# Modulated block: two feed-forward layers around attention and state-space mixing

A Trainium2 kernel in Tile, and a series of changes to it. Each change is traced through the code, then its result is given.

Most weights arrive by DMA in `raw` tiles; the layer weights are split into `w_hi` and `w_lo` and multiplied as three matmuls, as in `mm3`; `nextq` hands the split pieces out in one fixed order. Modulation vectors 2 to 8 are accumulated on VectorE in `acc` tiles and finished by short PE jobs that wait in `pe_fill` until `fill()` pops them. In the mixing stage sixteen gate projections run on PE, each followed by a `Tanh` into `gt`, while `events` places scan, attention and `gelu` work between them. `gt` reuses the `ssm_G0` and `ssm_G1` slots of `ssm["G"]`, which `s_mm` reads, and every PSUM bank is a tag with one slot. Tile orders engines by tile accesses and slot releases; inside `tc.manual_schedule(engines={E_.PE})` the PE instructions also keep the order of the code.

## The inputs

The reference program's inputs, by name, type and shape:

~~~text
x: float32 [1, 256, 1024]
c: float32 [1, 1024]
w_ada: float32 [1, 1024, 9216]
b_ada: float32 [1, 9216]
norm_ffn1: float32 [1, 1024]
w_ffn1_in: float32 [1, 1024, 5632]
w_ffn1_out: float32 [1, 2816, 1024]
norm_mix: float32 [1, 1024]
w_in: float32 [1, 1024, 4096]
lam_re: float32 [1, 32, 64]
lam_im: float32 [1, 32, 64]
log_dt: float32 [1, 32]
ssm_b_re: float32 [1, 32, 64, 16]
ssm_b_im: float32 [1, 32, 64, 16]
ssm_c_re: float32 [1, 32, 16, 64]
ssm_c_im: float32 [1, 32, 16, 64]
ssm_d: float32 [1, 512]
w_glu: float32 [1, 512, 512]
b_glu: float32 [1, 512]
w_br_att: float32 [1, 512, 1024]
w_br_ssm: float32 [1, 512, 1024]
w_out: float32 [1, 1024, 1024]
norm_ffn2: float32 [1, 1024]
w_ffn2_in: float32 [1, 1024, 5632]
w_ffn2_out: float32 [1, 2816, 1024]
norm_final: float32 [1024]
~~~

## The kernel

This version passes the check below. Parts that the changes do not touch are left out, as marked.

~~~python
import math
from collections import deque
from contextlib import ExitStack
import concourse.bass as bass
import concourse.tile as tile
from concourse import mybir
from concourse._compat import with_exitstack
from concourse.masks import make_identity
F32 = mybir.dt.float32
F32R = mybir.dt.float32r
I32 = mybir.dt.int32
AF = mybir.ActivationFunctionType
ALU = mybir.AluOpType
S = 256
D = 1024
FF = 2816
KD = D // 128
NPAIR = FF // 256
HEADS = 8
SCALE = 0.125
EPS = 1e-6
MAGIC = 12582912.0
NC4 = S // 4
NRAW = 4
LATE = 6
NSPLIT = 5
AHEAD = 4
FILL_DELAY = 4
PUMP = 1
MIX_ADA = (0, 0, 1, 1, 1, 1, 1, 1, 1, 1, 1, 1, 1, 1)
HOLD = 3
RAWS = 2
KTILES = 7
WARM = (10, 0, 2, 2, 4)
HOOKS = ((3, 6, 7, 9), (6, 9, 10, 11))
ORDERED = 2
E_ = mybir.EngineType
MAN = None
STREAMED = ("h_hi", "h_lo", "big0", "big1", "ssm_L", "ssm_Pr", "ssm_Pi")
FILL = (
    ("ones", "cols0", "ada0", "ada1", "ada2", "ada3", "ada4"),
    ("ident", "cols", "ada5", "ada6", "ada7", "ada8", "dq", "ldt"),
    ("sel", "hbglu", "dt", "mag", "ang", "si", "co", "a_r", "a_i"),
    ("rows1", "nf") + tuple(f"scr{i}" for i in range(7)),
)
PAD0 = 384
PADW = 32
WN = 128
@with_exitstack
def kernel_body(ctx, tc, T, out):
    nc = tc.nc
    parts = {}
    def part(name):
        parts[name] = ctx.enter_context(tc.tile_pool(name=name, bufs=1))
        return parts[name]
    part("const")
    place = {}
    for i in range(5):
        for t in (STREAMED if i == 0 else ()) + (f"a{i}",):
            place[t] = f"str{i}"
        for t in FILL[i] if i < 4 else ():
            place[t] = f"fill{i}"
    part("str0").tile([128, PAD0 // 4], F32, name="pad0")
# ... lines 64 to 68 left out
    part("wts").tile([128, PADW // 4], F32, name="padw")
    place.update(w_hi="wts", w_lo="wts")
    pool = part("pool")
    class Const:
        def tile(self, shape, dt, name):
            return parts[place.get(name, "const")].tile(shape, dt, name=name)
    const = Const()
    psum = ctx.enter_context(tc.tile_pool(name="psum", bufs=1, space=bass.MemoryType.PSUM))
    def bank(i):
        return psum.tile([128, 512], F32, tag=f"bank{i}", name=f"bank{i}")
    def sb(tag, shape, dt=F32, bufs=1, name=None):
        return parts[place.get(tag, "pool")].tile(shape, dt, tag=tag, name=name or tag, bufs=bufs)
    x, w_ada, w_in = T["x"], T["w_ada"][0], T["w_in"][0]
    NFF = FF // 128
    raw_items = []
    quanta = []
    def add_unit(view, srcs, halves):
        raw_items.append(("w", view, srcs))
        for f in halves:
            quanta.append((len(raw_items) - 1, f))
    def in_unit(w, c0):
        add_unit(
            [KD, 256], [(slice(None), w[:, c0:c0 + 256].rearrange("(k p) c -> p k c", p=128))],
            [lambda r: r[:, :, 0:128], lambda r: r[:, :, 128:256]],
        )
    def two_unit(w, c0, c1):
        add_unit(
            [KD, 256],
            [(slice(128 * i, 128 * i + 128), w[:, c:c + 128].rearrange("(k p) c -> p k c", p=128))
             for i, c in enumerate((c0, c1))],
            [lambda r: r[:, :, 0:128], lambda r: r[:, :, 128:256]],
        )
    def row_unit(w, k0):
        add_unit(
            [2, D], [(slice(None), w[k0 * 128:(k0 + 2) * 128, :].rearrange("(k p) c -> p k c", p=128))],
            [lambda r: r[:, 0:1, :], lambda r: r[:, 1:2, :]],
        )
    def ada_unit(v, j):
        raw_items.append(("a", [2, D], [(
            slice(None),
            w_ada[j * 256:(j + 1) * 256, v * D:(v + 1) * D].rearrange("(k p) c -> p k c", p=128),
        )], v, j))
    def ada_block(b):
        raw_items.append(("b", [KD, 256], [
            (slice(128 * n, 128 * n + 128),
             w_ada[:, v * D + b * 128:v * D + (b + 1) * 128].rearrange("(k p) c -> p k c", p=128))
            for n, v in enumerate((1, 0))
        ]))
    def ffn_plan(first):
        if first:
            pairs = [(first,)] + [(j, j + 1) for j in range(first + 1, NFF, 2)]
            outs = [2, 2, 4] + [2] * (len(pairs) - 3)
        else:
            pairs = [(j, j + 1) for j in range(0, NFF, 2)]
            outs = [0] + [2] * (len(pairs) - 1)
        plan, o = [], 0
        for p, n in zip(pairs, outs):
            plan.append(("in", p))
            for _ in range(min(n, NFF - HOLD - o)):
                plan.append(("out", o))
                o += 1
        while o < NFF - HOLD:
            plan.append(("out", o))
            o += 1
        return plan
    def ffn_units(w_gu, w_down, first, spread):
        spread = deque(spread)
        units = []
        if first:
            fc = first * 128
            for kb in range(KD):
                ada_block(kb)
                src = w_gu[kb * 128:(kb + 1) * 128, :].rearrange("p (g f) -> p g f", g=2)[:, :, 0:fc]
                raw_items.append(("s", kb, src))
                for n in range(2):
                    quanta.append((len(raw_items) - 1, lambda r, n=n: r[n]))
        for kind, a in ffn_plan(first) + [("out", o) for o in range(NFF - HOLD, NFF)]:
            if kind == "in":
                if len(a) == 2:
                    units.append(lambda a=a: in_unit(w_gu, a[0] * 128))
                    units.append(lambda a=a: in_unit(w_gu, FF + a[0] * 128))
                else:
                    units.append(lambda a=a: two_unit(w_gu, a[0] * 128, FF + a[0] * 128))
            elif a % 2 == 0:
                units.append(lambda a=a: row_unit(w_down, a))
        total, put, room = len(spread), 0, len(units) - 5
        for n, u in enumerate(units):
            u()
            while put < total and put * room < total * (n + 1):
                ada_unit(*spread.popleft())
                put += 1
    ffn_units(T["w_ffn1_in"][0], T["w_ffn1_out"][0], KTILES, [(v, j) for v in (2, 4, 3) for j in range(4)])
    mix_ada = deque((v, j) for v in (5, 7, 6) for j in range(4))
    def mix_sprinkle(n=1):
        for _ in range(n):
            if mix_ada:
                ada_unit(*mix_ada.popleft())
    def quarter_units(w, n):
        for j in range(n):
            add_unit(
                [4, 512], [(slice(None), w[:, j * 512:(j + 1) * 512].rearrange("(k p) c -> p k c", p=128))],
                [lambda r: r[:, :, 0:256], lambda r: r[:, :, 256:512]],
            )
    def v_units():
        for j in range(2):
            add_unit(
                [4, 512], [(slice(None), w_in[j * 512:(j + 1) * 512, 1024:1536].rearrange("(k p) c -> p k c", p=128))],
                [lambda r: r[:, 0:2, :], lambda r: r[:, 2:4, :]],
            )
    for n, c0 in enumerate((0, 256, 512, 768, 1536, 1792)):
        if n == 4:
            v_units()
        in_unit(w_in, c0)
        mix_sprinkle(MIX_ADA[n])
    for j in range(8):
        in_unit(w_in, 2048 + 256 * j)
        mix_sprinkle(MIX_ADA[6 + j])
    quarter_units(T["w_glu"][0], 1)
    quarter_units(T["w_br_att"][0], 2)
    quarter_units(T["w_br_ssm"][0], 2)
    for j in range(4):
        row_unit(T["w_out"][0], 2 * j)
    assert not mix_ada
    ffn_units(T["w_ffn2_in"][0], T["w_ffn2_out"][0], 0, [(8, j) for j in range(4)])
    state = {"loaded": 0, "split": 0, "q": 0, "bank": 3}
    done = set()
    raw_tiles = {}
    split_tiles = {}
    acc = {}
    pe_fill = deque()
    held = {}
    def load():
        while state["loaded"] < len(raw_items):
            i = state["loaded"]
            item = raw_items[i]
            own = item[0] == "s"
            ring = held.setdefault(own, [])
            size = 4 if own else NRAW
            if len(ring) >= size and ring[-size] not in done:
                break
            ring.append(i)
            if own:
                slot, src = item[1] % 4, item[2]
                fc = src.shape[2]
                if slot < 2:
                    r = [sb(f"a{1 + 2 * slot + n}", [128, 1, fc]) for n in range(2)]
                    for n in range(2):
                        nc.sync.dma_start(out=r[n], in_=src[:, n:n + 1, :])
                else:
                    g = sb(f"ssm_G{slot - 2}", [128, 2, fc])
                    nc.sync.dma_start(out=g, in_=src)
                    r = [g[:, n:n + 1, :] for n in range(2)]
            else:
                a, b = item[1]
                r = sb("raw", [128, 2048], bufs=NRAW)[:, 0:a * b].rearrange("p (a b) -> p a b", a=a)
                for cs, src in item[2]:
                    nc.sync.dma_start(out=r[:, :, cs], in_=src)
            raw_tiles[i] = r
            state["loaded"] += 1
    def consume_ada(i):
        v, j = raw_items[i][3:]
        r = raw_tiles.pop(i)
        if j == 0:
            acc[v] = sb("acc", [128, D], bufs=2)
        a = acc[v]
        for k in range(2):
            cs = csil[:, 2 * j + k, 0:1]
            if j == 0 and k == 0:
                nc.vector.tensor_scalar(a, r[:, k, :], cs, None, op0=ALU.mult)
            else:
                nc.vector.scalar_tensor_tensor(out=a, in0=r[:, k, :], scalar=cs, in1=a, op0=ALU.mult, op1=ALU.add)
        if j == 3:
            ada_done(v)
    def finish(i):
        done.add(i)
        load()
    def run_ada(i):
        while i < len(raw_items) and raw_items[i][0] == "a" and i not in done:
            consume_ada(i)
            finish(i)
            i += 1
    def split_hi(k):
        i, view = quanta[k]
        r = view(raw_tiles[i])
        a, b = r.shape[1:]
        hi = sb("w_hi", [128, 1024], F32R, bufs=NSPLIT)[:, 0:a * b].rearrange("p (a b) -> p a b", a=a)
        nc.scalar.copy(hi, r)
        state["split"] += 1
        return k, r, hi
    def split_lo(k, r, hi):
        i = quanta[k][0]
        a, b = r.shape[1:]
        lo = sb("w_lo", [128, 1024], F32R, bufs=NSPLIT)[:, 0:a * b].rearrange("p (a b) -> p a b", a=a)
# ... lines 262 to 267 left out
    def ensure_split(q):
        while state["split"] <= min(q, len(quanta) - 1) and quanta[state["split"]][0] in raw_tiles:
            split_lo(*split_hi(state["split"]))
    def fill(force=False):
        if pe_fill and (force or pe_fill[0][0] <= state["q"]):
            pe_fill.popleft()[1]()
    def nextq(ahead=AHEAD):
        q = state["q"]
        state["q"] += 1
        ensure_split(q + ahead)
        assert q in split_tiles
        return split_tiles.pop(q)
    def mm3(o, st, mv, first, last):
        nc.tensor.matmul(o, st[0], mv[0], start=first, stop=False)
        nc.tensor.matmul(o, st[0], mv[1], start=False, stop=False)
        nc.tensor.matmul(o, st[1], mv[0], start=False, stop=last)
    rows = [const.tile([n, 128], F32, name=f"rows{i}") for i, n in enumerate((8, 80, 56))]
# ... lines 285 to 291 left out
    def small_loads():
        r0 = 0
        for nm in ("lam_re", "lam_im"):
            nc.gpsimd.dma_start(out=rows[2][r0:r0 + 16, :], in_=T[nm][0].rearrange("(i g) p -> i (g p)", g=2))
            r0 += 16
        for nm, n in (("norm_mix", 8), ("norm_ffn2", 8), ("ssm_d", 4), ("b_glu", 4)):
            nc.gpsimd.dma_start(out=rows[2][r0:r0 + n, :], in_=T[nm].rearrange("o (k p) -> (o k) p", p=128))
            r0 += n
        nc.gpsimd.dma_start(out=ldt2, in_=T["log_dt"].rearrange("o (i g) -> (o g) i", g=2))
    ones = const.tile([128, 128], F32, name="ones")
    nc.vector.memset(ones, 1.0)
    one1 = ones[:, 0:1]
    mhalf = const.tile([128, 2], F32, name="mhalf")
    nc.vector.memset(mhalf, -0.5)
    ident = const.tile([128, 128], F32, name="ident")
    make_identity(nc, ident)
    csil = const.tile([128, KD, 32], F32, name="csil")
    nc.gpsimd.memset(csil, 0.0)
    xT = const.tile([128, KD, S], F32, name="xT")
    ldt2 = const.tile([2, 16], F32, name="ldt2")
    sel = const.tile([2, 2, 64], F32, name="sel")
    cols0 = const.tile([128, 80], F32, name="cols0")
    cols = const.tile([128, 56], F32, name="cols")
    bada = cols0[:, 0:72].rearrange("p (v k) -> p v k", k=KD)
    ldt = const.tile([128, 16], F32, name="ldt")
    norm_cols = {1: cols0[:, 72:80], 4: cols[:, 32:40], 7: cols[:, 40:48]}
    hbglu = const.tile([128, 4], F32, name="hbglu")
    dq = const.tile([128, 16], F32, name="dq")
    lam_r, lam_i = cols[:, 0:16], cols[:, 16:32]
    def small_inputs():
        p = bank(7)
        nc.tensor.transpose(p[:, 0:56], rows[2], ident[0:56, 0:56])
        nc.tensor.matmul(p[:, 64:80], sel.rearrange("k a b -> k (a b)"), ldt2, start=True, stop=True)
        nc.vector.tensor_copy(cols, p[:, 0:56])
        nc.vector.tensor_copy(ldt, p[:, 64:80])
        nc.vector.tensor_scalar(hbglu, cols[:, 52:56], 0.5, None, op0=ALU.mult)
        dv = dq.rearrange("p (j n) -> p j n", n=4)
        for n in range(4):
            nc.scalar.copy(dv[96:128, :, n], cols[32 * n:32 * n + 32, 48:52])
    ada = {v: const.tile([128, KD], F32, name=f"ada{v}") for v in range(9)}
    def ada_cols(v, p, ks):
        o, b, g = ada[v][:, ks], bada[:, v, ks], norm_cols[v][:, ks] if v in norm_cols else None
        if len(p.shape) == 3:
            o, b, g = (z if z is None else z.rearrange("p (q n) -> p q n", n=2) for z in (o, b, g))
        if v in norm_cols:
            nc.vector.scalar_tensor_tensor(out=o, in0=p, scalar=1.0, in1=b, op0=ALU.add, op1=ALU.add)
            nc.vector.tensor_tensor(out=o, in0=o, in1=g, op=ALU.mult)
        else:
            nc.vector.tensor_tensor(out=o, in0=p, in1=b, op=ALU.add)
            if v % 3 == 2:
                nc.vector.tensor_scalar(o, o, 0.5, None, op0=ALU.mult)
    def spacer():
        p = bank(state["bank"])
        nc.tensor.transpose(p[:, 0:8], rows[0], ident[0:8, 0:8])
    def ada_done(v):
        a = acc.pop(v)
        def sums():
            p = bank(state["bank"])
            for q in range(4):
                nc.tensor.matmul(
                    p[32 * q:32 * q + 32, 0:256], ones[:, 0:32], a[:, q * 256:(q + 1) * 256], start=True, stop=True,
                    tile_position=(0, 32 * q),
                )
            rs = sb("ada_rows", [128, 256])
            nc.scalar.copy(rs, p[:, 0:256])
            pe_fill.appendleft((state["q"] + 1, lambda: turn_rows(rs)))
        def turn_rows(rs):
            p = bank(state["bank"])
            for n in range(2):
                nc.tensor.transpose(p[:, n * 128:n * 128 + 128], rs[:, n * 128:(n + 1) * 128], ident)
            ada_cols(v, p[:, 0:256].rearrange("p (n q c) -> p q n c", n=2, q=4)[:, :, :, 0], slice(0, KD))
            pe_fill.append((state["q"] + 2, spacer))
        pe_fill.append((state["q"] + FILL_DELAY, sums))
    block_sb = {}
    def ada_block_mm(b):
        i = 2 * b
        r = raw_tiles.pop(i)
        p = bank(7)
        for k in range(KD):
            q = 32 * (k % 4)
            nc.tensor.matmul(
                p[q:q + 32, 0:256], csil[:, k, :], r[:, k, :], start=(k < 4), stop=(k >= 4), tile_position=(0, q)
            )
        finish(i)
        a = sb("acc", [128, 256], bufs=2)
        nc.scalar.copy(a, p[:, 0:256])
        block_sb[b] = a
    def ada_block_cols(b):
        a = block_sb.pop(b)
        p = bank(7)
        for n in range(2):
            nc.tensor.matmul(p[:, n:n + 1], a[:, n * 128:(n + 1) * 128], one1, start=True, stop=True)
        ks = slice(b, b + 1)
        ada_cols(1, p[:, 0:1], ks)
        ada_cols(0, p[:, 1:2], ks)
    def rstd_of(sums):
        r = sb("rstd", [128, 4], bufs=2)
        nc.vector.tensor_scalar(r[:, 0:2], sums, 1.0 / D, EPS, op0=ALU.mult, op1=ALU.add)
        nc.gpsimd.tensor_tensor(out=r[:, 2:4], in0=r[:, 0:2], in1=mhalf, op=ALU.pow)
        return r[:, 2:4]
    def rstd_rows(r, p):
        dg = sb("diag", [128, S])
        nc.vector.tensor_tensor(
            out=dg.rearrange("p (t c) -> p t c", t=2), in0=ident.unsqueeze(1).to_broadcast([128, 2, 128]),
            in1=r.unsqueeze(2).to_broadcast([128, 2, 128]), op=ALU.mult,
        )
        nc.tensor.matmul(p[:, 0:S], ones, dg, start=True, stop=True)
        return p[:, 0:S]
    def new_h():
        return sb("h_hi", [128, KD, S], F32R), sb("h_lo", [128, KD, S], F32R)
    def make_h(h, l, rb, ks):
        A, B = ada[3 * l + 1], ada[3 * l]
        pend = []
        def low():
            k, t = pend.pop(0)
            nc.vector.scalar_tensor_tensor(
                out=h[1][:, k, :], in0=t, scalar=B[:, k:k + 1], in1=h[0][:, k, :].bitcast(F32),
                op0=ALU.add, op1=ALU.subtract,
            )
# ... lines 411 to 421 left out
    def hk(h, k):
        return h[0][:, k, :], h[1][:, k, :]
    def tile_b(o, w, h, nk, c0=0):
        hi, lo = w
        for k in range(nk):
            mm3(o, (hi[:, k, c0:c0 + 128], lo[:, k, c0:c0 + 128]), hk(h, k), k == 0, k == nk - 1)
    def out_banks():
        bs = [bank(4 + j) for j in range(4)]
        return [bs[j // 2][:, (j % 2) * S:(j % 2) * S + S] for j in range(KD)]
    def proj_mm(ob, w, a, j, first, last):
        mm3_o = ob[j]
        wj = (w[0][:, 0, j * 128:(j + 1) * 128], w[1][:, 0, j * 128:(j + 1) * 128])
        nc.tensor.matmul(mm3_o, wj[0], a[0], start=first and j % 2 == 0, stop=False)
        nc.tensor.matmul(mm3_o, wj[0], a[1], start=False, stop=False)
        nc.tensor.matmul(mm3_o, wj[1], a[0], start=False, stop=last and j % 2 == 1)
# ... lines 437 to 441 left out
        def add():
            for j in js:
                nc.vector.scalar_tensor_tensor(
                    out=xT[:, j, :], in0=ob[j], scalar=gate[:, j:j + 1], in1=xT[:, j, :], op0=ALU.mult, op1=ALU.add
                )
        return add
    def add_to(o, a):
        nc.vector.tensor_tensor(out=o, in0=o, in1=a, op=ALU.add)
    def square(g, sq):
        nc.scalar.activation(sq, xT[:, 2 * g:2 * g + 2, :], AF.Square)
    def token_sums(p, parts, first=True, last=True):
        for n, z in enumerate(parts):
            for t in range(2):
                nc.tensor.matmul(
                    p[:, t:t + 1], z[:, t * 128:(t + 1) * 128], one1, start=(first and n == 0 and t == 0),
                    stop=(last and n == len(parts) - 1 and t == 1),
                )
        return p[:, 0:2]
# ... lines 460 to 495 left out
    XW = S + 2
    def raw_rows(l, first_tag):
        A, B = ada[3 * l + 1], ada[3 * l]
# ... lines 499 to 506 left out
        def each(g):
            for n in range(2):
                j = 2 * g + n
                hi, lo = xg[g][:, n, 0, 0:S], xg[g][:, n, 1, 0:S]
                nc.scalar.activation(hi, xT[:, j, :], AF.Copy, scale=A[:, j:j + 1])
                stt(lo, xT[:, j, :], A[:, j:j + 1], hi.bitcast(F32), ALU.mult, ALU.subtract)
        return xg, each
    def raw_pair(xg, bs, ahead=AHEAD, mid=None, late=None):
        w = [nextq(ahead)]
        if mid:
# ... lines 517 to 525 left out
    def act_tile(g):
        return sb(f"a{g % 5}", [128, 2, 2, S], F32R)
    def ffn_evac(dst, pg, pu, f):
        hi, lo = dst[:, :, 0, :], dst[:, :, 1, :]
        nc.scalar.activation(f, pg, AF.Silu)
        nc.vector.tensor_tensor(out=f, in0=f, in1=pu, op=ALU.mult)
        nc.scalar.copy(hi, f)
        nc.vector.tensor_tensor(out=lo, in0=f, in1=hi.bitcast(F32), op=ALU.subtract)
    def evac_tile(g):
        return sb(("silu", "act_f")[g % 2], [128, 2, S])
    def ffn(h, gate, first, step, each, prepare=None, raw=None, final=False):
        acts = {}
        ng = 0 if first else 4
# ... lines 539 to 612 left out
    def small(name, shape=P16):
        return const.tile(list(shape), F32, name=name)
    scr_n = iter(range(1000))
    def tt(o, a, b, op):
        nc.vector.tensor_tensor(out=o, in0=a, in1=b, op=op)
    def stt(o, a, s, b, op0, op1):
        nc.vector.scalar_tensor_tensor(out=o, in0=a, scalar=s, in1=b, op0=op0, op1=op1)
    def ts1(o, a, s0, op0, s1=None, op1=None):
        if op1 is None:
            nc.vector.tensor_scalar(o, a, s0, None, op0=op0)
        else:
            nc.vector.tensor_scalar(o, a, s0, s1, op0=op0, op1=op1)
    def scratch(n):
        return [const.tile(P16, F32, name=f"scr{next(scr_n)}") for _ in range(n)]
# ... lines 627 to 649 left out
    PI_A = 3.140625
    PI_B = 0.0009670257568359375
    PI_C = 6.277114152908325e-07
# ... lines 653 to 684 left out
    def together(*gens):
        gens = list(gens)
        while gens:
            for g in list(gens):
                if next(g, gens) is gens:
                    gens.remove(g)
                else:
                    yield
# ... lines 693 to 702 left out
    def csq(o_r, o_i, a_r, a_i):
        t, = scratch(1)
        tt(t, a_i, a_i, ALU.mult)
        stt(o_i, a_r, 2.0, a_i, ALU.mult, ALU.mult)
        tt(o_r, a_r, a_r, ALU.mult)
        tt(o_r, o_r, t, ALU.subtract)
# ... lines 709 to 713 left out
    def ssm_loads():
        for i, nm in enumerate(("ssm_b_re", "ssm_b_im")):
            nc.sync.dma_start(out=b_raw[i], in_=T[nm][0].rearrange("(i g) p c -> (g p) i c", g=2))
        for i, nm in enumerate(("ssm_c_re", "ssm_c_im")):
            nc.sync.dma_start(out=c_raw[i][:, :, 0, :], in_=T[nm][0].rearrange("(j g) c p -> (g c) j p", g=8))
            nc.gpsimd.tensor_copy(c_raw[i][:, :, 1, :], c_raw[i][:, :, 0, :])
    def bc(a, n):
        return a.unsqueeze(2).to_broadcast([128, 16, n])
    Gp = [sb(f"big{i}", [128, 16, 4, 2, 16]) for i in range(2)]
    def ssm_prep():
# ... lines 724 to 755 left out
        R = sb("ssm_R", [128, 16, NC4])
        yield
        yield
        nc.scalar.copy(R, bc(mag, NC4))
        nc.gpsimd.memset(R[:, :, 0:1], 0.0)
        ssm["R"] = R
        yield
        pw = pcs
        def place(dst, tau, srcs):
            for d, s in zip(dst, srcs):
                for g in range(2):
                    nc.scalar.copy(d[64 * g:64 * g + 64, :, tau, g, :], s[64 * g:64 * g + 64])
# ... lines 768 to 774 left out
            yield
        yield
        place(Gp, 0, cur)
        prep_ok[0] = False
        yield
        yield
        yield
        Cc = pcs[1]
        for i in range(2):
            p = bank(2)
            for j in range(4):
                nc.tensor.transpose(
                    p[:, j * 128:(j + 1) * 128], c_raw[i][:, j].rearrange("p a b -> p (a b)"), ident
                )
            pv = p.rearrange("p (i g c) -> p i g c", g=2, c=16)
            for g in range(2):
                rs = slice(64 * g, 64 * g + 64)
                for d in (Cc[i][rs], Cm[i][rs, :, g, :]):
                    nc.scalar.activation(d, pv[rs, :, g, :], AF.Copy, scale=-1.0 if i else 1.0)
            yield
        G = [sb(f"ssm_G{i}", [128, 16, 128]) for i in range(2)]
        for i in range(2):
            for q in range(4):
                p = bank(2)
                for n in range(4):
                    nc.tensor.transpose(
                        p[:, n * 128:(n + 1) * 128],
                        Gp[i][:, 4 * q + n].rearrange("p t g c -> p (t g c)"), ident,
                    )
                nc.scalar.copy(
                    G[i][:, 4 * q:4 * q + 4, :].rearrange("p a b -> p (a b)"), p
                )
                yield
        ssm["G"] = G
        p = bank(2)
        for j in range(4):
            for n in range(2):
                for q in range(4):
                    nc.tensor.matmul(
                        p[32 * q:32 * q + 32, j * 128:(j + 1) * 128],
                        Cm[n][:, 4 * j + q].rearrange("p g c -> p (g c)"),
# ... lines 816 to 823 left out
        for j in range(4):
            nc.tensor.transpose(p[:, j * 128:(j + 1) * 128], kt[:, j * 128:(j + 1) * 128], ident)
        yield
        L = ssm_L
        pq = p.rearrange("p (i c) -> p i c", c=32)
        k0 = sb("ssm_U", [128, 16, 32])
        hi = slice(96, 128)
        tt(k0[hi], ident[hi, 96:128].unsqueeze(1).to_broadcast([32, 16, 32]),
           dq[hi].unsqueeze(2).to_broadcast([32, 16, 32]), ALU.mult)
        tt(k0[hi], k0[hi], pq[hi], ALU.add)
        for t0 in range(4):
            rs = slice(32 * t0, 32 * t0 + 32)
            for t1 in range(t0, 4):
                s = 3 - (t1 - t0)
                src = k0[hi] if s == 3 else pq[32 * s:32 * s + 32]
                nc.scalar.copy(L[rs, :, t1, :], src)
        ssm["L"] = L
        yield
        H = [sb(f"big{i}", [128, 16, 4, 2, 16]) for i in range(2)]
# ... lines 843 to 864 left out
        E = [(si, co)]
# ... lines 866 to 887 left out
    dist = const.tile([128, S], F32, name="dist")
    def attn_consts():
        di = sb("h_t", [128, S], I32, bufs=3)
        nc.gpsimd.iota(di, pattern=[[-1, S]], base=128, channel_multiplier=1)
        nc.vector.tensor_copy(dist, di)
        nc.gpsimd.affine_select(
            out=dist, in_=dist, compare_op=ALU.is_ge, fill=1.0e32, base=128,
            pattern=[[-1, S]], channel_multiplier=1,
        )
    def prepare(kb, i):
        at = HOOKS[kb == 1]
        if i == at[0]:
# ... lines 900 to 912 left out
    def warm(n):
        for _ in range(n):
            nc.tensor.matmul(warm_p[:, 0:WN], ones, ones[:, 0:1].to_broadcast([128, WN]), start=True, stop=True)
    warm(WARM[0])
    nc.scalar.activation(const.tile([128, 1], F32, name="act0"), one1, AF.Silu)
# ... lines 918 to 920 left out
    ss = const.tile([128, 2], F32, name="ss0")
    xb = [bank(j) for j in range(4)]
    def x_copy(j, engine):
        engine(xT[:, 2 * j:2 * j + 2, :].rearrange("p a b -> p (a b)"), xb[j])
# ... lines 925 to 960 left out
    def step1():
        fill()
        pump(PUMP)
    def pump(n, early=False):
        for _ in range(n):
            if prep_ok[0] or not early:
                next(prep, None)
    xg = []
    def raw_start(l, first_tag):
        g, f = raw_rows(l, first_tag)
        xg[:] = g
        return f
    def scaled(o, p, rb, bias, c):
        nc.vector.tensor_tensor(out=o, in0=p[:, 0:S], in1=rb, op=ALU.mult)
        nc.vector.tensor_copy(bias[:, c:c + 1], p[:, S:S + 1])
    def norm_pair(total, b, bs):
        rb, p = sb("at_bias", [128, S]), bank(b)
        r = rstd_of(token_sums(p, total()))
        dg = sb("diag", [128, S])
        def mid():
            nc.vector.tensor_tensor(
                out=dg.rearrange("p (t c) -> p t c", t=2), in0=ident.unsqueeze(1).to_broadcast([128, 2, 128]),
                in1=r.unsqueeze(2).to_broadcast([128, 2, 128]), op=ALU.mult,
            )
        def late():
            nc.tensor.matmul(p[:, 256:512], ones, dg, start=True, stop=True)
            nc.scalar.copy(rb, p[:, 256:512])
# ... lines 988 to 994 left out
    raw_pair(xg, pairs[0], 2)
    rb = norm_pair(total, 2, pairs[1])
    for _ in prep:
        pass
    kT = sb("kT", [128, 4, S])
    attn_consts()
    def raw_evac(n):
        for c in range(2):
            j = 2 * n + c
            t = sb("act_f", [128, 2, S])[:, c, :]
            scaled(t, pairs[n][c], rb, qb, j)
            nc.scalar.activation((qT, kT)[j // 4][:, j % 4, :], t, AF.Identity, bias=qb[:, j:j + 1])
    raw_evac(0)
    raw_pair(xg, pairs[2])
    raw_evac(1)
    pairs.append([bank(0), bank(1)])
    raw_pair(xg, pairs[3])
    raw_evac(2)
# ... lines 1013 to 1017 left out
    for q in range(4):
        w = nextq()
        for kk in range(2):
            k = 2 * q + kk
            for t in range(2):
                ts = slice(t * 128, (t + 1) * 128)
                mm3(vb[t], (h[0][:, k, ts], h[1][:, k, ts]), (w[0][:, kk, :], w[1][:, kk, :]), k == 0, k == KD - 1)
    for t in range(2):
        nc.scalar.copy(vt[t], vb[t])
    S_b = {}
    def s_mm(f):
        S_b[f] = (bank(2), bank(3))
        for i in range(8):
            for n in range(2):
                nc.tensor.matmul(
                    S_b[f][n][:, i * 64:(i + 1) * 64], ssm["G"][n][:, 8 * f + i, :],
                    U[:, 8 * f + i, 0:NC4], start=True, stop=True,
                )
    pe_fill.appendleft((0, spacer))
    gates = ExitStack()
    gates.enter_context(tc.manual_schedule(engines={E_.PE}))
    U = sb("ssm_U", [128, 16, NC4 + 1])
    nc.gpsimd.memset(U[:, :, 0:1], 0.0)
    for j in range(4):
        p = bank(4 + j)[:, 0:S]
        tile_b(p, nextq(), h, KD)
        fill()
        pv = p.rearrange("p (c t) -> p t c", t=4)
        for n in range(4):
            for t in range(4):
                o = U[32 * t:32 * t + 32, 4 * j + n, 1:NC4 + 1]
                i_ = pv[32 * n:32 * n + 32, t, :]
                if t < 2:
                    nc.scalar.copy(o, i_)
                else:
                    nc.vector.tensor_copy(o, i_)
        if j == 2:
            s_mm(0)
    Xs = {}
    scan_b = []
    def scan(f):
        Pr, Pi = (t[:, 8 * f:8 * f + 8, :] for t in ssm["P"])
        Rf = ssm["R"][:, 8 * f:8 * f + 8, :].rearrange("p a b -> p (a b)")
        sr, si = (b.rearrange("p (a b) -> p a b", a=8) for b in S_b[f])
        shp = [128, 8, NC4]
        ac = sb(f"a{f}", [128, 2] + shp[1:])
        a, c = ac[:, 0], ac[:, 1]
        if f == 0:
            scan_b.append(sb("a3", [128, 2] + shp[1:]))
        b = scan_b[0][:, f]
        flat = lambda z: z.rearrange("p a b -> p (a b)")
        tt(a, Pr, sr, ALU.mult)
        tt(b, Pi, si, ALU.mult)
        tt(a, a, b, ALU.add)
        tt(c, Pr, si, ALU.mult)
        tt(b, Pi, sr, ALU.mult)
        tt(c, c, b, ALU.subtract)
        yield
        z = sb("a2", [128, 2] + shp[1:])
        zr, zi = z[:, 0], z[:, 1]
        nc.vector.tensor_tensor_scan(out=flat(zr), data0=Rf, data1=flat(a), initial=0.0, op0=ALU.mult, op1=ALU.add)
        nc.vector.tensor_tensor_scan(out=flat(zi), data0=Rf, data1=flat(c), initial=0.0, op0=ALU.mult, op1=ALU.add)
        xr, xi = a, c
        tt(xr, Pr, zr, ALU.mult)
        yield
        tt(b, Pi, zi, ALU.mult)
        tt(xr, xr, b, ALU.subtract)
        tt(xi, Pr, zi, ALU.mult)
        tt(b, Pi, zr, ALU.mult)
        tt(xi, xi, b, ALU.add)
        Xs[f] = (xr, xi)
        yield
    Y_b = {}
    def y_mm(f, m):
        if m == 0:
            Y_b[f] = bank(2 + f)
        jj, t = divmod(m, 4)
        o = Y_b[f][:, jj * S + t * NC4:jj * S + (t + 1) * NC4]
        for y in range(3):
            for n in range(4):
                i = 4 * jj + n
                ii = 8 * f + i
                if y < 2:
                    st, mv = ssm["H"][y][:, ii, t].rearrange("p g c -> p (g c)"), Xs[f][y][:, i, :]
                else:
                    st, mv = ssm["L"][:, ii, t, :], U[:, ii, 1:NC4 + 1]
                nc.tensor.matmul(
                    o[32 * n:32 * n + 32], st, mv, start=(y == 0), stop=(y == 2), tile_position=(0, 32 * n)
                )
    yg = {}
    def gelu(f):
        if f == 0:
            yt = sb("a2", [128, 4, S])
            yg.update({j: yt[:, j, :] for j in range(4)})
        for j in range(2):
            nc.scalar.activation(
                yg[2 * f + j].rearrange("p (c t) -> p t c", t=4),
                Y_b[f][:, j * S:(j + 1) * S].rearrange("p (t c) -> p t c", t=4), AF.Gelu_apprx_tanh,
            )
    at_s = []
    sc_b = {}
    pn = {}
    ya = []
    pv_b = {}
    def qk_mm(j):
        for i in range(2):
            sc_b[2 * j + i] = bank(6 * i)
        for c, r in ((slice(0, 128), slice(0, 128)), (slice(128, 384), slice(128, 256))):
            for i in range(2):
                o = 64 * i
                nc.tensor.matmul(
                    sc_b[2 * j + i][:, c], qT[o:o + 64, j, r], kT[o:o + 64, j, 0:r.stop], start=True, stop=True
                )
    def softmax(hd):
        p = sc_b.pop(hd)
        bt = sb("at_bias", [128, S])
        nc.scalar.mul(bt, dist, -(2.0 ** -(hd + 1)) / SCALE)
        if not at_s:
            at_s.append(sb("a4", [128, 2, 512]))
        s = at_s[0][:, hd % 2, 0:384]
        st = sb("at_st", [128, 8], bufs=2)
        e = sb("at_e", [128, 384], bufs=2)
        regs = [(slice(0, 128), slice(128, 256)), (slice(128, 384), slice(0, 256))]
        for n, (r, b) in enumerate(regs):
            nc.vector.tensor_tensor_reduce(
                out=s[:, r], in0=bt[:, b], in1=p[:, r], scale=1.0, scalar=-3.0e38,
                op0=ALU.add, op1=ALU.max, accum_out=st[:, n:n + 1],
            )
        nc.vector.tensor_scalar(st[:, 2:4], st[:, 0:2], -SCALE, None, op0=ALU.mult)
        for n, (r, b) in enumerate(regs):
            nc.scalar.activation(
                e[:, r], s[:, r], AF.Exp, bias=st[:, 2 + n:3 + n], scale=SCALE, accum_out=st[:, 4 + n:5 + n]
            )
        nc.vector.reciprocal(st[:, 6:8], st[:, 4:6])
        for n, (r, b) in enumerate(regs):
            nc.vector.tensor_scalar(e[:, r], e[:, r], st[:, 6 + n:7 + n], None, op0=ALU.mult)
        pn[hd] = e
    pts = {}
    def p_t(hd):
        e = pn.pop(hd)
        p = bank((1, 7)[hd % 2])
        for n in range(3):
            nc.tensor.transpose(p[:, n * 128:(n + 1) * 128], e[:, n * 128:(n + 1) * 128], ident)
        t = sb(("silu", "act_f")[hd % 2], [128, 384])
        nc.scalar.copy(t[:, 0:256], p[:, 0:256])
        nc.scalar.copy(t[:, 256:384], p[:, 256:384])
        pts[hd] = t
    def pv_mm(hd):
        if hd % 2 == 0:
            return
        j = hd // 2
        p = bank(7)
        pv_b[j] = p
        if not ya:
            ya.extend(sb(n, [128, 4, S], F32R) for n in ("ssm_Pr", "ssm_Pi"))
        for n in range(2):
            for i in (hd - 1, hd):
                o = 64 * (i % 2)
                cs = slice(i * 64, i * 64 + 64)
                if n == 0:
                    nc.tensor.matmul(p[o:o + 64, 0:256], vt[0][:, cs], pts[i][:, 0:256], start=True, stop=False)
                else:
                    nc.tensor.matmul(p[o:o + 64, 128:256], vt[1][:, cs], pts.pop(i)[:, 256:384], start=False, stop=True)
        if hd % 2 == 1:
            pp = pv_b.pop(j)[:, 0:S]
            nc.scalar.copy(ya[0][:, j, :], pp)
            nc.vector.tensor_tensor(out=ya[1][:, j, :], in0=pp, in1=ya[0][:, j, :].bitcast(F32), op=ALU.subtract)
    sg = [scan(0), scan(1)]
    gt = [sb(f"ssm_G{i}", [128, KD, S]) for i in range(2)]
    events = {}
    state["bank"] = 1
    def at(n, f, *a):
        events.setdefault(n, []).append((f, a))
    at(2, s_mm, 1)
    for n in range(3):
        at(n, lambda: next(sg[0], None))
        at(n + 2, lambda: next(sg[1], None))
    for j in range(4):
        for i in range(2):
            at(3 * j + 5, p_t, 2 * j + i)
            at(min(3 * j + 7, 15), pv_mm, 2 * j + i)
    for j in range(4):
        at(3 * j + 2, qk_mm, j)
        for i in range(2):
            at(3 * j + 2, softmax, 2 * j + i)
    narrow = deque((f, m) for f in range(2) for m in range(8))
    at(11, gelu, 0)
    at(14, gelu, 1)
    for n in range(16):
        g, j = divmod(n, 8)
        p = bank((4, 5, 7, 1)[n] if n < 4 else 4 + n % 2)[:, 0:S]
        hi, lo = nextq()
        for k in range(KD):
            mm3(p, (hi[:, k, :], lo[:, k, :]), hk(h, k), k == 0, k == KD - 1)
            if n > 7 and k % 3 == 1 and narrow:
                y_mm(*narrow.popleft())
        nc.scalar.activation(gt[g][:, j, :], p, AF.Tanh, scale=0.5)
        for f, a in events.get(n, []):
            f(*a)
        fill()
    gates.close()
    yy = (sb("h_hi", [128, KD, S], F32R), sb("h_lo", [128, KD, S], F32R))
    yh = [y[:, 0:4, :] for y in yy]
    ys = [y[:, 4:8, :] for y in yy]
    for j in range(4):
        nc.scalar.copy(yh[0][:, j, :], yg[j])
        nc.vector.tensor_tensor(out=yh[1][:, j, :], in0=yg[j], in1=yh[0][:, j, :].bitcast(F32), op=ALU.subtract)
# ... lines 1225 to 1250 left out
    for q in range(4):
# ... lines 1252 to 1256 left out
        p3 = p.rearrange("p (a b) -> p a b", a=2)
        js = slice(2 * q, 2 * q + 2)
        mt = sb(f"a{3 + q % 2}", [128, 2, S])
        stt(mt, gt[1][:, js, :], 1.0, p3, ALU.add, ALU.mult)
        tt(m1[:, js, :], m1[:, js, :], mt, ALU.add)
        nc.scalar.copy(mg[0][:, js, :], m1[:, js, :])
        tt(mg[1][:, js, :], m1[:, js, :], mg[0][:, js, :].bitcast(F32), ALU.subtract)
    state["bank"] = 3
    ob = out_banks()
    for k in range(KD - HOLD):
# ... lines 1267 to 1269 left out
        fill()
    while pe_fill:
        fill(True)
    ws = [nextq(ahead=NSPLIT - 1 - i) for i in range(HOLD)]
    ks = range(KD - HOLD, KD)
    each = raw_start(2, 0)
    turn.enter_context(tc.manual_schedule())
    total = proj_tail(ob, ws, [(mg[0][:, k, :], mg[1][:, k, :]) for k in ks], ada[5], each)
    fb = {}
    nc.sync.dma_start(out=rows[0], in_=T["norm_final"].rearrange("(k p) -> k p", p=128))
    nf = const.tile([128, KD], F32, name="nf")
    def final_gain():
        p = bank(3)
        nc.tensor.transpose(p[:, 0:KD], rows[0], ident[0:8, 0:8])
        nc.vector.tensor_copy(nf, p[:, 0:KD])
    pe_fill.append((state["q"] + 8, final_gain))
    def each(g):
        if g == 0:
            for t in range(2):
                for c in range(2):
                    fb[t, c] = bank((0, 1, 4, 5)[2 * t + c])
        for j in (2 * g, 2 * g + 1):
            z = sb("h_t", [128, S], bufs=3)
            nc.scalar.activation(z, xT[:, j, :], AF.Copy, scale=nf[:, j:j + 1])
            for t in range(2):
                nc.tensor.transpose(
                    fb[t, j // 4][:, (j % 4) * 128:(j % 4 + 1) * 128], z[:, t * 128:(t + 1) * 128], ident
                )
    h = new_h()
    rb = []
    def raw2(i, act):
        bg, bu = [bank(0), bank(1)], [bank(2), bank(3)]
        b = sb("rawc", [128, 4], bufs=2)
        raw_pair(xg, bg, 2 if i == 0 else AHEAD)
        if i == 0:
            rb.append(norm_pair(total, 6, bu))
        s, f = evac_tile(0), evac_tile(1)
        for c in range(2):
# ... lines 1308 to 1329 left out
_INS = ["x", "c", "w_ada", "b_ada", "norm_ffn1", "w_ffn1_in", "w_ffn1_out", "norm_mix", "w_in",
# ... lines 1331 to 1333 left out
_OUTS = [((1, 256, 1024), "float32")]
def kernel(**inputs):
# ... lines 1336 to 1342 left out
    for name in _INS:
        a = _np.ascontiguousarray(inputs[name])
        arrays[f"in_{name}_dram"] = a
        args[name] = nc.dram_tensor(f"in_{name}_dram", a.shape, _mybir.dt.from_np(a.dtype), kind="ExternalInput").ap()
    outs = []
    for i, (shape, dtype) in enumerate(_OUTS):
        dt = _mybir.dt.from_np(_np.dtype(dtype))
        outs.append(nc.dram_tensor(f"out_{i}_dram", shape, dt, kind="ExternalOutput").ap())
# ... lines 1351 to 1355 left out
~~~

## The check

Each version is built for the chip and then run in the instruction-level simulator with its race detector on. The run must end, and the outputs must be finite and agree with the reference within bounds. A version can fail by a data race (a PSUM bank conflict among them), a semaphore race, a deadlock, NaN or inf, wrong values, a read of memory that it has not written, or a refusal by the build. The simulator fills memory that was never written with NaN and refuses most reads of bytes that still belong to an earlier tile. Tile gives a tile its slot at its first write; tiles of one tag take their slots in the order in which the code first writes them, while other ready work may be reordered; a deadlock over slots is found when the kernel is built.

## Change 1, to the kernel above

~~~diff
--- before.py
+++ after.py
@@ -1024,15 +1024,6 @@
                 mm3(vb[t], (h[0][:, k, ts], h[1][:, k, ts]), (w[0][:, kk, :], w[1][:, kk, :]), k == 0, k == KD - 1)
     for t in range(2):
         nc.scalar.copy(vt[t], vb[t])
-    S_b = {}
-    def s_mm(f):
-        S_b[f] = (bank(2), bank(3))
-        for i in range(8):
-            for n in range(2):
-                nc.tensor.matmul(
-                    S_b[f][n][:, i * 64:(i + 1) * 64], ssm["G"][n][:, 8 * f + i, :],
-                    U[:, 8 * f + i, 0:NC4], start=True, stop=True,
-                )
     pe_fill.appendleft((0, spacer))
     gates = ExitStack()
     gates.enter_context(tc.manual_schedule(engines={E_.PE}))
@@ -1051,8 +1042,15 @@
                     nc.scalar.copy(o, i_)
                 else:
                     nc.vector.tensor_copy(o, i_)
-        if j == 2:
-            s_mm(0)
+    S_b = {}
+    def s_mm(f):
+        S_b[f] = (bank(2), bank(3))
+        for i in range(8):
+            for n in range(2):
+                nc.tensor.matmul(
+                    S_b[f][n][:, i * 64:(i + 1) * 64], ssm["G"][n][:, 8 * f + i, :],
+                    U[:, 8 * f + i, 0:NC4], start=True, stop=True,
+                )
     Xs = {}
     scan_b = []
     def scan(f):
@@ -1182,24 +1180,30 @@
             pp = pv_b.pop(j)[:, 0:S]
             nc.scalar.copy(ya[0][:, j, :], pp)
             nc.vector.tensor_tensor(out=ya[1][:, j, :], in0=pp, in1=ya[0][:, j, :].bitcast(F32), op=ALU.subtract)
+    s_mm(0)
     sg = [scan(0), scan(1)]
     gt = [sb(f"ssm_G{i}", [128, KD, S]) for i in range(2)]
     events = {}
     state["bank"] = 1
     def at(n, f, *a):
         events.setdefault(n, []).append((f, a))
+    qk_mm(0)
+    for i in range(2):
+        softmax(i)
     at(2, s_mm, 1)
     for n in range(3):
         at(n, lambda: next(sg[0], None))
         at(n + 2, lambda: next(sg[1], None))
     for j in range(4):
+        n = 3 * j + (j > 0)
         for i in range(2):
-            at(3 * j + 5, p_t, 2 * j + i)
-            at(min(3 * j + 7, 15), pv_mm, 2 * j + i)
-    for j in range(4):
-        at(3 * j + 2, qk_mm, j)
+            at(n + 3, p_t, 2 * j + i)
+            at(n + 5, pv_mm, 2 * j + i)
+    for j in range(1, 4):
+        n = 3 * j + 1
+        at(n, qk_mm, j)
         for i in range(2):
-            at(3 * j + 2, softmax, 2 * j + i)
+            at(n, softmax, 2 * j + i)
     narrow = deque((f, m) for f in range(2) for m in range(8))
     at(11, gelu, 0)
     at(14, gelu, 1)
~~~

The change issues `s_mm(0)`, `qk_mm(0)` and the first two `softmax` calls ahead of the gate loop and moves the later attention events to new steps. Two things are to be checked: whether PE order reaches `s_mm(1)` without waiting on a `Tanh` into `gt`, which takes the `ssm_G` slots, and whether each `p_t` finds `silu` and `act_f` released by the preceding `pv_mm`.

`gt` takes the single `ssm_G0` slot, so `Tanh` 0 waits for the last read of `ssm["G"]`, which is in `s_mm(1)`. PE's order is `s_mm(0)`, `qk_mm(0)`, projections 0, 1 and 2 with any `fill()` jobs in bank 1 between them, then `s_mm(1)` from `events[2]`. `(4, 5, 7, 1)[n]` puts the three projections in banks 4, 5 and 7, which the `U` copies of `j` = 0, 1 and 3 have emptied, so none waits on a `Tanh`. Banks 2 and 3 are freed by `scan(0)`, which reads `sr` and `si` only before its first `yield`, in `events[0]`. `s_mm(1)` runs, and projection 4 comes back to bank 4 after it.

The offset `3 * j + (j > 0)` is 0, 4, 7, 10. `p_t` pairs fall on steps 3, 7, 10, 13 and `pv_mm` on 5, 9, 12, 15. Each odd `pv_mm` reads both `silu` and `act_f`, so the refills at 7, 10 and 13 follow reads at 5, 9 and 12. At steps 7 and 10 `p_t` is registered ahead of `softmax`, so `at_e` with two slots is free too.

Verdict: it passes the check.

Result: the version passed the check.

## Change 2, to the kernel above

~~~diff
--- before.py
+++ after.py
@@ -27,7 +27,7 @@
 AHEAD = 4
 FILL_DELAY = 4
 PUMP = 1
-MIX_ADA = (0, 0, 1, 1, 1, 1, 1, 1, 1, 1, 1, 1, 1, 1)
+MIX_ADA = (0, 0, 1, 1, 1, 1, 0, 0, 0, 0, 1, 1, 1, 1)
 HOLD = 3
 RAWS = 2
 KTILES = 7
@@ -154,11 +154,13 @@
         total, put, room = len(spread), 0, len(units) - 5
         for n, u in enumerate(units):
             u()
-            while put < total and put * room < total * (n + 1):
+            while put < total and put * room < (
+                total * (n + 1) if total < 16 else max(12 * (n + 1), 20 * (n + 1) - 4 * room)
+            ):
                 ada_unit(*spread.popleft())
                 put += 1
-    ffn_units(T["w_ffn1_in"][0], T["w_ffn1_out"][0], KTILES, [(v, j) for v in (2, 4, 3) for j in range(4)])
-    mix_ada = deque((v, j) for v in (5, 7, 6) for j in range(4))
+    ffn_units(T["w_ffn1_in"][0], T["w_ffn1_out"][0], KTILES, [(v, j) for v in (2, 4, 3, 5) for j in range(4)])
+    mix_ada = deque((v, j) for v in (7, 6) for j in range(4))
     def mix_sprinkle(n=1):
         for _ in range(n):
             if mix_ada:
@@ -1155,7 +1157,7 @@
     pts = {}
     def p_t(hd):
         e = pn.pop(hd)
-        p = bank((1, 7)[hd % 2])
+        p = bank(1)
         for n in range(3):
             nc.tensor.transpose(p[:, n * 128:(n + 1) * 128], e[:, n * 128:(n + 1) * 128], ident)
         t = sb(("silu", "act_f")[hd % 2], [128, 384])
@@ -1182,6 +1184,7 @@
             pp = pv_b.pop(j)[:, 0:S]
             nc.scalar.copy(ya[0][:, j, :], pp)
             nc.vector.tensor_tensor(out=ya[1][:, j, :], in0=pp, in1=ya[0][:, j, :].bitcast(F32), op=ALU.subtract)
+    s_mm(0)
     sg = [scan(0), scan(1)]
     gt = [sb(f"ssm_G{i}", [128, KD, S]) for i in range(2)]
     events = {}
~~~

The change moves the four `ada[5]` units into the first `ffn_units` with a new pacing bound, puts every `p_t` in bank 1, and adds a second `s_mm(0)` call. Two things are to be checked: whether `scan(0)` reads banks that the repeated `s_mm(0)` could take and fill, and whether the pacing places all sixteen units so that each `ada` column is ready before its use.

The first `s_mm(0)`, at `j == 2`, binds `S_b[0]` to tiles of banks 2 and 3; the second binds it to new ones. `sg = [scan(0), scan(1)]` only creates generators, which look up `S_b[f]` at their first `next`, in `events[0]` for `scan(0)`. The first pair has no reader, so its slots free when its sixteen matmuls end. `U` blocks 0 to 7 are complete after `j` = 1, so the second call computes the same sums. Projections 0, 1 and 2 then use banks 4, 5 and 7, and PE reaches `s_mm(1)` without a `Tanh`.

The first `ffn_units` has 15 input and 11 output units, so `room` is 21. With m = n + 1 the bound is max(12m, 20m - 84). The last unit needs 15 * 21 = 315, passed at m = 20 by 316. The bound never drops below 12m, the earlier pace of `ada[2]`, `ada[4]` and `ada[3]`. `MIX_ADA` sums to eight for the eight remaining units, and `while pe_fill:` drains the queue before `ada[5]`, `ada[7]` and `ada[6]` are read.

Verdict: it passes the check.

Result: the version passed the check.

## Change 3, to the kernel above

This one passes the check and is taken as given; a later change starts from it.

~~~diff
--- before.py
+++ after.py
@@ -139,9 +139,7 @@
             for kb in range(KD):
                 ada_block(kb)
                 src = w_gu[kb * 128:(kb + 1) * 128, :].rearrange("p (g f) -> p g f", g=2)[:, :, 0:fc]
-                raw_items.append(("s", kb, src))
-                for n in range(2):
-                    quanta.append((len(raw_items) - 1, lambda r, n=n: r[n]))
+                add_unit([2, fc], [(slice(None), src)], [lambda r: r[:, 0:1, :], lambda r: r[:, 1:2, :]])
         for kind, a in ffn_plan(first) + [("out", o) for o in range(NFF - HOLD, NFF)]:
             if kind == "in":
                 if len(a) == 2:
@@ -196,33 +194,13 @@
     split_tiles = {}
     acc = {}
     pe_fill = deque()
-    held = {}
     def load():
-        while state["loaded"] < len(raw_items):
+        while state["loaded"] < len(raw_items) and (state["loaded"] < NRAW or state["loaded"] - NRAW in done):
             i = state["loaded"]
-            item = raw_items[i]
-            own = item[0] == "s"
-            ring = held.setdefault(own, [])
-            size = 4 if own else NRAW
-            if len(ring) >= size and ring[-size] not in done:
-                break
-            ring.append(i)
-            if own:
-                slot, src = item[1] % 4, item[2]
-                fc = src.shape[2]
-                if slot < 2:
-                    r = [sb(f"a{1 + 2 * slot + n}", [128, 1, fc]) for n in range(2)]
-                    for n in range(2):
-                        nc.sync.dma_start(out=r[n], in_=src[:, n:n + 1, :])
-                else:
-                    g = sb(f"ssm_G{slot - 2}", [128, 2, fc])
-                    nc.sync.dma_start(out=g, in_=src)
-                    r = [g[:, n:n + 1, :] for n in range(2)]
-            else:
-                a, b = item[1]
-                r = sb("raw", [128, 2048], bufs=NRAW)[:, 0:a * b].rearrange("p (a b) -> p a b", a=a)
-                for cs, src in item[2]:
-                    nc.sync.dma_start(out=r[:, :, cs], in_=src)
+            a, b = raw_items[i][1]
+            r = sb("raw", [128, 2048], bufs=NRAW)[:, 0:a * b].rearrange("p (a b) -> p a b", a=a)
+            for cs, src in raw_items[i][2]:
+                nc.sync.dma_start(out=r[:, :, cs], in_=src)
             raw_tiles[i] = r
             state["loaded"] += 1
     def consume_ada(i):
~~~

## Change 4, on top of change 3

This one passes the check and is taken as given; a later change starts from it.

~~~diff
--- before.py
+++ after.py
@@ -338,7 +338,7 @@
             for n in range(2):
                 nc.tensor.transpose(p[:, n * 128:n * 128 + 128], rs[:, n * 128:(n + 1) * 128], ident)
             ada_cols(v, p[:, 0:256].rearrange("p (n q c) -> p q n c", n=2, q=4)[:, :, :, 0], slice(0, KD))
-            pe_fill.append((state["q"] + 2, spacer))
+            pe_fill.appendleft((state["q"] + 1, spacer))
         pe_fill.append((state["q"] + FILL_DELAY, sums))
     block_sb = {}
     def ada_block_mm(b):
@@ -759,7 +759,7 @@
         yield
         Cc = pcs[1]
         for i in range(2):
-            p = bank(2)
+            p = bank(3)
             for j in range(4):
                 nc.tensor.transpose(
                     p[:, j * 128:(j + 1) * 128], c_raw[i][:, j].rearrange("p a b -> p (a b)"), ident
@@ -773,7 +773,7 @@
         G = [sb(f"ssm_G{i}", [128, 16, 128]) for i in range(2)]
         for i in range(2):
             for q in range(4):
-                p = bank(2)
+                p = bank(2 + q % 2)
                 for n in range(4):
                     nc.tensor.transpose(
                         p[:, n * 128:(n + 1) * 128],
@@ -784,7 +784,7 @@
                 )
                 yield
         ssm["G"] = G
-        p = bank(2)
+        p = bank(3)
         for j in range(4):
             for n in range(2):
                 for q in range(4):
@@ -1002,18 +1002,6 @@
                 mm3(vb[t], (h[0][:, k, ts], h[1][:, k, ts]), (w[0][:, kk, :], w[1][:, kk, :]), k == 0, k == KD - 1)
     for t in range(2):
         nc.scalar.copy(vt[t], vb[t])
-    S_b = {}
-    def s_mm(f):
-        S_b[f] = (bank(2), bank(3))
-        for i in range(8):
-            for n in range(2):
-                nc.tensor.matmul(
-                    S_b[f][n][:, i * 64:(i + 1) * 64], ssm["G"][n][:, 8 * f + i, :],
-                    U[:, 8 * f + i, 0:NC4], start=True, stop=True,
-                )
-    pe_fill.appendleft((0, spacer))
-    gates = ExitStack()
-    gates.enter_context(tc.manual_schedule(engines={E_.PE}))
     U = sb("ssm_U", [128, 16, NC4 + 1])
     nc.gpsimd.memset(U[:, :, 0:1], 0.0)
     for j in range(4):
@@ -1029,8 +1017,15 @@
                     nc.scalar.copy(o, i_)
                 else:
                     nc.vector.tensor_copy(o, i_)
-        if j == 2:
-            s_mm(0)
+    S_b = {}
+    def s_mm(f):
+        S_b[f] = (bank(2), bank(3))
+        for i in range(8):
+            for n in range(2):
+                nc.tensor.matmul(
+                    S_b[f][n][:, i * 64:(i + 1) * 64], ssm["G"][n][:, 8 * f + i, :],
+                    U[:, 8 * f + i, 0:NC4], start=True, stop=True,
+                )
     Xs = {}
     scan_b = []
     def scan(f):
@@ -1133,7 +1128,7 @@
     pts = {}
     def p_t(hd):
         e = pn.pop(hd)
-        p = bank((1, 7)[hd % 2])
+        p = bank(1)
         for n in range(3):
             nc.tensor.transpose(p[:, n * 128:(n + 1) * 128], e[:, n * 128:(n + 1) * 128], ident)
         t = sb(("silu", "act_f")[hd % 2], [128, 384])
@@ -1160,40 +1155,39 @@
             pp = pv_b.pop(j)[:, 0:S]
             nc.scalar.copy(ya[0][:, j, :], pp)
             nc.vector.tensor_tensor(out=ya[1][:, j, :], in0=pp, in1=ya[0][:, j, :].bitcast(F32), op=ALU.subtract)
+    s_mm(0)
     sg = [scan(0), scan(1)]
     gt = [sb(f"ssm_G{i}", [128, KD, S]) for i in range(2)]
     events = {}
     state["bank"] = 1
     def at(n, f, *a):
         events.setdefault(n, []).append((f, a))
-    at(2, s_mm, 1)
+    for j in range(4):
+        n = 4 * j
+        at(n, qk_mm, j)
+        for i in range(2):
+            at(n, softmax, 2 * j + i)
+            at(n + 1 + i, p_t, 2 * j + i)
+            at(n + 3, pv_mm, 2 * j + i)
     for n in range(3):
         at(n, lambda: next(sg[0], None))
         at(n + 2, lambda: next(sg[1], None))
-    for j in range(4):
-        for i in range(2):
-            at(3 * j + 5, p_t, 2 * j + i)
-            at(min(3 * j + 7, 15), pv_mm, 2 * j + i)
-    for j in range(4):
-        at(3 * j + 2, qk_mm, j)
-        for i in range(2):
-            at(3 * j + 2, softmax, 2 * j + i)
+    at(1, s_mm, 1)
     narrow = deque((f, m) for f in range(2) for m in range(8))
-    at(11, gelu, 0)
-    at(14, gelu, 1)
+    at(12, gelu, 0)
+    at(13, gelu, 1)
     for n in range(16):
         g, j = divmod(n, 8)
-        p = bank((4, 5, 7, 1)[n] if n < 4 else 4 + n % 2)[:, 0:S]
+        p = bank(4 + n % 2)[:, 0:S]
         hi, lo = nextq()
         for k in range(KD):
             mm3(p, (hi[:, k, :], lo[:, k, :]), hk(h, k), k == 0, k == KD - 1)
-            if n > 7 and k % 3 == 1 and narrow:
+            if n > 5 and k % 3 == 1 and narrow:
                 y_mm(*narrow.popleft())
         nc.scalar.activation(gt[g][:, j, :], p, AF.Tanh, scale=0.5)
         for f, a in events.get(n, []):
             f(*a)
         fill()
-    gates.close()
     yy = (sb("h_hi", [128, KD, S], F32R), sb("h_lo", [128, KD, S], F32R))
     yh = [y[:, 0:4, :] for y in yy]
     ys = [y[:, 4:8, :] for y in yy]
~~~

## Change 5, on top of change 4

~~~diff
--- before.py
+++ after.py
@@ -308,22 +308,17 @@
             nc.scalar.copy(dv[96:128, :, n], cols[32 * n:32 * n + 32, 48:52])
     ada = {v: const.tile([128, KD], F32, name=f"ada{v}") for v in range(9)}
     def ada_cols(v, p, ks):
-        o, b, g = ada[v][:, ks], bada[:, v, ks], norm_cols[v][:, ks] if v in norm_cols else None
-        if len(p.shape) == 3:
-            o, b, g = (z if z is None else z.rearrange("p (q n) -> p q n", n=2) for z in (o, b, g))
+        o, b = ada[v][:, ks], bada[:, v, ks]
         if v in norm_cols:
             nc.vector.scalar_tensor_tensor(out=o, in0=p, scalar=1.0, in1=b, op0=ALU.add, op1=ALU.add)
-            nc.vector.tensor_tensor(out=o, in0=o, in1=g, op=ALU.mult)
+            nc.vector.tensor_tensor(out=o, in0=o, in1=norm_cols[v][:, ks], op=ALU.mult)
         else:
             nc.vector.tensor_tensor(out=o, in0=p, in1=b, op=ALU.add)
             if v % 3 == 2:
                 nc.vector.tensor_scalar(o, o, 0.5, None, op0=ALU.mult)
-    def spacer():
-        p = bank(state["bank"])
-        nc.tensor.transpose(p[:, 0:8], rows[0], ident[0:8, 0:8])
     def ada_done(v):
         a = acc.pop(v)
-        def sums():
+        def do_cols():
             p = bank(state["bank"])
             for q in range(4):
                 nc.tensor.matmul(
@@ -332,14 +327,12 @@
                 )
             rs = sb("ada_rows", [128, 256])
             nc.scalar.copy(rs, p[:, 0:256])
-            pe_fill.appendleft((state["q"] + 1, lambda: turn_rows(rs)))
-        def turn_rows(rs):
-            p = bank(state["bank"])
             for n in range(2):
-                nc.tensor.transpose(p[:, n * 128:n * 128 + 128], rs[:, n * 128:(n + 1) * 128], ident)
-            ada_cols(v, p[:, 0:256].rearrange("p (n q c) -> p q n c", n=2, q=4)[:, :, :, 0], slice(0, KD))
-            pe_fill.appendleft((state["q"] + 1, spacer))
-        pe_fill.append((state["q"] + FILL_DELAY, sums))
+                nc.tensor.matmul(
+                    p[:, 256 + n:264:2], rs[:, n * 128:(n + 1) * 128], ident[:, ::32], start=True, stop=True
+                )
+            ada_cols(v, p[:, 256:264], slice(0, KD))
+        pe_fill.append((state["q"] + FILL_DELAY, do_cols))
     block_sb = {}
     def ada_block_mm(b):
         i = 2 * b
@@ -756,7 +749,6 @@
         prep_ok[0] = False
         yield
         yield
-        yield
         Cc = pcs[1]
         for i in range(2):
             p = bank(3)
@@ -1092,15 +1084,12 @@
     pn = {}
     ya = []
     pv_b = {}
-    def qk_mm(j):
-        for i in range(2):
-            sc_b[2 * j + i] = bank(6 * i)
-        for c, r in ((slice(0, 128), slice(0, 128)), (slice(128, 384), slice(128, 256))):
-            for i in range(2):
-                o = 64 * i
-                nc.tensor.matmul(
-                    sc_b[2 * j + i][:, c], qT[o:o + 64, j, r], kT[o:o + 64, j, 0:r.stop], start=True, stop=True
-                )
+    def qk_mm(hd):
+        j, o = hd // 2, 64 * (hd % 2)
+        p = bank(0)
+        sc_b[hd] = p
+        nc.tensor.matmul(p[:, 0:128], qT[o:o + 64, j, 0:128], kT[o:o + 64, j, 0:128], start=True, stop=True)
+        nc.tensor.matmul(p[:, 128:384], qT[o:o + 64, j, 128:256], kT[o:o + 64, j, :], start=True, stop=True)
     def softmax(hd):
         p = sc_b.pop(hd)
         bt = sb("at_bias", [128, S])
@@ -1162,13 +1151,12 @@
     state["bank"] = 1
     def at(n, f, *a):
         events.setdefault(n, []).append((f, a))
-    for j in range(4):
-        n = 4 * j
-        at(n, qk_mm, j)
-        for i in range(2):
-            at(n, softmax, 2 * j + i)
-            at(n + 1 + i, p_t, 2 * j + i)
-            at(n + 3, pv_mm, 2 * j + i)
+    for hd in range(8):
+        n = 2 * hd - (hd > 6)
+        at(n, qk_mm, hd)
+        at(n, softmax, hd)
+        at(n + 1, p_t, hd)
+        at(n + 2, pv_mm, hd)
     for n in range(3):
         at(n, lambda: next(sg[0], None))
         at(n + 2, lambda: next(sg[1], None))
@@ -1178,7 +1166,7 @@
     at(13, gelu, 1)
     for n in range(16):
         g, j = divmod(n, 8)
-        p = bank(4 + n % 2)[:, 0:S]
+        p = bank(4 + n % 3)[:, 0:S]
         hi, lo = nextq()
         for k in range(KD):
             mm3(p, (hi[:, k, :], lo[:, k, :]), hk(h, k), k == 0, k == KD - 1)
@@ -1254,7 +1242,7 @@
         p = bank(3)
         nc.tensor.transpose(p[:, 0:KD], rows[0], ident[0:8, 0:8])
         nc.vector.tensor_copy(nf, p[:, 0:KD])
-    pe_fill.append((state["q"] + 8, final_gain))
+    pe_fill.append((state["q"] + 30, final_gain))
     def each(g):
         if g == 0:
             for t in range(2):
~~~

The change merges `sums` and `turn_rows` into `do_cols` with strided `ident` matmuls, removes `spacer`, schedules attention per head, rotates gates over three banks, and delays `final_gain`. Two things are to be checked: whether `p[:, 256:264]` holds the sums in the column order `ada_cols` expects, and whether `final_gain` writes `nf` before `each` reads it, with `ada[8]` work queued after it still in time.

Rows 32q to 32q + 31 of `rs` all hold the sums of `a[:, q * 256:(q + 1) * 256]`. `ident[:, ::32]` has columns 0, 32, 64 and 96, so output column q gives partition m the sum of feature 256q + 128n + m. `p[:, 256 + n:264:2]` places it at 256 + 2q + n. Column 256 + k thus holds chunk k = 2q + n, the order of `ada[v]`. The second `start=True` is harmless: the Trainium skill's PSUM page says it clears written bits, not data, and nothing accumulates here.

The second feed-forward has 33 units, 66 quanta and `room` 28, so the `ada[8]` units follow units 0, 7, 14 and 21. The last loads once the item four before it, unit 18 with quanta 36 and 37, is done. Splits run at most four ahead, so `do_cols` is queued past `q` + 30, when `fill()` has already popped `final_gain`. The version it starts from popped `sums` and `turn_rows` there; one pop now serves `do_cols`. `each` scales `xT` after the `ada[8]` add, so `nf` is written.

Verdict: it passes the check.

Result: the version passed the check.

## Change 6, on top of change 1

~~~diff
--- before.py
+++ after.py
@@ -1024,6 +1024,15 @@
                 mm3(vb[t], (h[0][:, k, ts], h[1][:, k, ts]), (w[0][:, kk, :], w[1][:, kk, :]), k == 0, k == KD - 1)
     for t in range(2):
         nc.scalar.copy(vt[t], vb[t])
+    S_b = {}
+    def s_mm(f):
+        S_b[f] = (bank(2), bank(3))
+        for i in range(8):
+            for n in range(2):
+                nc.tensor.matmul(
+                    S_b[f][n][:, i * 64:(i + 1) * 64], ssm["G"][n][:, 8 * f + i, :],
+                    U[:, 8 * f + i, 0:NC4], start=True, stop=True,
+                )
     pe_fill.appendleft((0, spacer))
     gates = ExitStack()
     gates.enter_context(tc.manual_schedule(engines={E_.PE}))
@@ -1209,7 +1218,7 @@
     at(14, gelu, 1)
     for n in range(16):
         g, j = divmod(n, 8)
-        p = bank((4, 5, 7, 1)[n] if n < 4 else 4 + n % 2)[:, 0:S]
+        p = bank(4 + n % 2)[:, 0:S]
         hi, lo = nextq()
         for k in range(KD):
             mm3(p, (hi[:, k, :], lo[:, k, :]), hk(h, k), k == 0, k == KD - 1)
~~~

The change adds an earlier copy of the `S_b` and `s_mm` definitions and makes every gate projection alternate between banks 4 and 5. Two things are to be checked: whether `s_mm` and `scan` use one and the same `S_b` after both definitions, and whether PE's manual order reaches `s_mm(1)` without a projection waiting on a `Tanh` whose `gt` tile needs an `ssm_G` slot.

Both copies bind the same two local names of `kernel_body`, and `s_mm` and `scan` look up `S_b` only when they run. No call of `s_mm` or `scan` stands between the two definitions. `s_mm(0)` and `s_mm(1)` are called after the second one, so they fill the second dictionary, and `scan` reads that one. The extra copy changes nothing.

`tc.manual_schedule(engines={E_.PE})` holds until `gates.close()`, so PE takes projections 0, 1 and 2 and then `s_mm(1)`, which `at(2, s_mm, 1)` places after the third projection. `bank(4 + n % 2)` gives them banks 4, 5 and 4, and each bank tag has one slot.

Projection 2 needs bank 4, which projection 0 holds until `Tanh` 0 has read it. `Tanh` 0 is the first write of `gt[0]`, whose tag `ssm_G0` has one slot, still held by `ssm["G"][0]`. The last readers of that tile are the matmuls of `s_mm(1)`. They stand behind projection 2 on PE. Projection 2 waits for `Tanh` 0, `Tanh` 0 for `s_mm(1)`, and `s_mm(1)` for projection 2: the circle closes, and the five `w_hi` and four `raw` slots fill up behind it.

Verdict: it deadlocks.

Result: the version deadlocked.

~~~text
DeadlockException: Deadlock detected!
Tile ssm_G0_3694 (needed by I-3756, InstActivation from kernel.py::1227) is waiting for a slot of tag 'ssm_G0' (without tag= or offset=, a tile's tag is its name) of pool 'pool' (bufs=1); all of that tag's slots are held by ssm_G0_1428.
Tile bank4_3810 (needed by I-3815, InstMatmult from kernel.py::281) is waiting for a slot of tag 'bank4' (without tag= or offset=, a tile's tag is its name) of pool 'psum' (bufs=1); all of that tag's slots are held by bank4_3727.
Tile w_hi_3873 (needed by I-3874, InstTensorCopy from kernel.py::255) is waiting for a slot of tag 'w_hi' (without tag= or offset=, a tile's tag is its name) of pool 'wts' (bufs=5); all of that tag's slots are held by w_hi_3574, w_hi_3619, w_hi_3728, w_hi_3771, w_hi_3811.
[cut]
~~~
